# A change to a kernel

A Trainium2 kernel in raw Bass for eight cores. Each change is traced through the code before it is run; then its result is given, and at the end why.

## The inputs

From the reference program:

~~~python
D_MODEL = 1024
BATCH = 8
SEQ = 2048
DEPTH = 4
DEC_BATCH = 128
DEC_SEQ = 4
PAST_LEN = 16384
PAGE_SIZE = 128
EPS = 1e-6
N_A = (DEPTH + 1) // 2
N_B = DEPTH // 2
CHUNK = 128
D_V = 2 * D_MODEL
H_A = 8
HD_A = D_V // H_A
POOL_WINDOWS = (2, 4, 8, 16)
N_POOL_GROUPS = len(POOL_WINDOWS)
GD_B = D_MODEL // N_POOL_GROUPS
POOL_BUF = max(POOL_WINDOWS) - 1
D_FF = 2816
CONV_W = 3
kernel_name = "hybrid_gmlp_pool_convffn_step"
def setup_inputs(seed: int = 0) -> dict:
    key = jax.random.key(seed)
    ks = jax.random.split(key, 20)
    f32 = jnp.float32
    nrm = lambda k, shape, s: jax.random.normal(k, shape, f32) * s
    return {
        "x_prompt": nrm(ks[0], (BATCH, SEQ, D_MODEL), 1.0),
        "x_sample": nrm(ks[1], (DEC_BATCH, DEC_SEQ, D_MODEL), 1.0),
        "state_pool": nrm(ks[2], (N_B, DEC_BATCH, POOL_BUF, D_MODEL), 1.0),
        "state_ffn_conv": nrm(ks[3], (DEPTH, DEC_BATCH, CONV_W - 1, D_FF), 0.5),
        "norm_mix": 1.0 + nrm(ks[4], (DEPTH, D_MODEL), 0.05),
        "norm_ffn": 1.0 + nrm(ks[5], (DEPTH, D_MODEL), 0.05),
        "norm_final": 1.0 + nrm(ks[6], (D_MODEL,), 0.05),
        "w_in_a": nrm(ks[7], (N_A, D_MODEL, 2 * D_V), D_MODEL ** -0.5),
        "g_v_a": 1.0 + nrm(ks[8], (N_A, D_V), 0.05),
        "w_s_a": nrm(ks[9], (N_A, H_A, CHUNK, CHUNK), CHUNK ** -0.5),
        "b_s_a": 1.0 + nrm(ks[10], (N_A, H_A, CHUNK), 0.05),
        "w_out_a": nrm(ks[11], (N_A, D_V, D_MODEL), D_V ** -0.5),
        "w_pool_b": nrm(ks[12], (N_B, N_POOL_GROUPS, GD_B, GD_B), GD_B ** -0.5),
        "scale_b": 1.0 + nrm(ks[13], (N_B, D_MODEL), 0.1),
        "w_gate": nrm(ks[14], (DEPTH, D_MODEL, D_FF), D_MODEL ** -0.5),
        "w_val": nrm(ks[15], (DEPTH, D_MODEL, D_FF), D_MODEL ** -0.5),
        "conv_w": nrm(ks[16], (DEPTH, CONV_W, D_FF), CONV_W ** -0.5),
        "conv_b": nrm(ks[17], (DEPTH, D_FF), 0.01),
        "w_down": nrm(ks[18], (DEPTH, D_FF, D_MODEL), D_FF ** -0.5),
    }
~~~

## The kernel

This version passes the check below. Parts that the changes do not touch are left out, as marked.

~~~python
import numpy as np
from contextlib import ExitStack
import concourse.bass as bass
import concourse.mybir as mybir
from concourse.bass_utils import run_bass_kernel_spmd
F32 = mybir.dt.float32
BF16 = mybir.dt.bfloat16
I32 = mybir.dt.int32
AF = mybir.ActivationFunctionType
ALU = mybir.AluOpType
N_CORES = 8
D = 1024
# ... lines 13 to 17 left out
NG = 2
NP = 1024
NS = 32
NT = NP + NS
TB = [0, 384, 768, 1056]
TW = [384, 384, 288]
KC = 8
# ... lines 25 to 33 left out
def span(c):
    return c * 128, (128 if c < 8 else NS)
def cols(tt):
    return slice(TB[tt], TB[tt + 1])
class Job:
    def __init__(self, name, f):
        self.name = name
        self.f = f
        self.banks = ()
        self.back = ()
    def __getitem__(self, k):
        return self.f[k]
class Plan:
    def __init__(self):
        self.jobs = []
        self.value = {}
        self.num = {}
        self.ready = {}
        self.clock = 0.0
        self.later = []
        self.nlater = 0
        self.tags = set()
# ... lines 56 to 62 stand in the diff
        self.live = []
        self.head = 0
        self.pos = 0
    def up(self, sig, key=None, by=1):
        self.value[sig] = self.value.get(sig, 0) + by
        self.num[sig, key] = self.value[sig]
        return sig, self.value[sig]
    def job(self, name, cost=0.0, **f):
        j = Job(name, f)
        self.jobs.append(j)
        self.clock += cost
        return j
    def at(self, t, fn):
        self.later.append((t, self.nlater, fn))
        self.nlater += 1
        self.later.sort(key=lambda x: (x[0], x[1]))
    def after(self, d, fn):
        self.at(self.clock + d, fn)
# ... lines 81 to 93 left out
    def oldest(self):
        return min((b for b in range(8) if b not in self.held), key=lambda b: self.age[b])
    def oldest_pair(self):
        free = [p for p in PAIRS if p[0] not in self.held and p[1] not in self.held]
# ... lines 98 to 108 stand in the diff
        self.units[key] = self.stream[-1]
    def pump(self):
        while self.pos < len(self.stream):
            u = self.stream[self.pos]
# ... lines 113 to 120 left out
            u["sem"] = f"d_ring{self.pos % NRS}"
# ... lines 122 to 126 left out
            u["landed"] = self.up(u["sem"], u["key"], 16)
            self.live.append(u)
            self.pos += 1
    def ensure(self, key):
        self.pump()
        assert "off" in self.units[key], key
        return self.units[key]
    def release(self, key, signal):
        u = self.units[key]
        u["freed_by"] = signal
# ... lines 137 to 139 left out
def make_plan():
    p = Plan()
    up, after, at = p.up, p.after, p.at
# ... lines 143 to 161 left out
    def load_x(g, c):
        buf, k = ("xq", c - 3) if g == 0 and 3 <= c < 6 else ("xs", c % 3)
        p.job("load_x", g=g, c=c, buf=buf, k=k)
        up(f"d_{buf}{k}", (g, c), 16)
    def h_stat(g, tt):
        p.job("h_stat", g=g, tt=tt)
        for c in range(3 * tt, 3 * tt + 3):
            up("hsq", (g, c))
        up("hst", (g, tt))
    def h_prod(g, tt):
        p.job("h_prod", g=g, tt=tt)
        for c in range(3 * tt, 3 * tt + 3):
            up("hprod", (g, c))
    def h_mm(g, c):
        j = p.job("h_mm", 0.5, g=g, c=c)
        up("hmm", (g, c))
        p.give(j, p.oldest_pair())
        s = up("hcopy", (g, c))
        p.ready[6 * g, c // 3] = s
        p.given_back(j.banks, s)
# ... lines 182 to 184 left out
    def x_turn(g, c, banks=None, stg=False):
        j = p.job("x_turn", 1.15, g=g, c=c, stg=stg)
        s = up("xt", (g, c))
        if stg:
# ... lines 189 to 194 stand in the diff
        p.give(j, p.oldest_pair())
        if g + 1 < NG:
            up("ysq", (g, c))
        p.given_back(j.banks, up("yout", (g, c)))
# ... lines 199 to 201 left out
            up(f"d_y{c % 3}", (g, c), 16)
    def tok_stats(sid, tt, toks, groups, own):
        j = p.job("tok_stats", 0.15 * len(toks), sid=sid, tt=tt, toks=toks, groups=groups, own=own)
        up("tok", (sid, tt))
# ... lines 206 to 215 stand in the diff
            up("ssq", (sid, tt))
            box.append(b)
        def s2():
            p.job("rstd", sid=sid, tt=tt, bank=box[0])
            p.held.remove(box[0])
            p.given_back(box, up("ln", (sid, tt)))
            up("rstd", (sid, tt))
        def s3(i):
            p.job("hn", sid=sid, to=to, tt=tt, gidx=gidx, k0=2 * i)
            up("hn", (to, 2 * i, tt))
# ... lines 226 to 231 stand in the diff
            after(d0 + 3.8 + 1.6 * i, lambda i=i: s3(i))
        after(d0 + 8.6, lambda: s3(3))
    def residual(sid, dc, tt, sq, pl=None):
        up("res", (sid, dc, tt))
        if sq and 2 <= dc < 7:
            up("fold", (sid, dc - 1, tt))
        if sq:
            up("sq", (sid, dc, tt))
        if sq == "pool":
            up("xg", (sid, dc, tt))
    def pool_tile(g, l, sid, tt, done):
# ... lines 243 to 246 left out
        def stats():
            toks = [(i, c * 128, span(c)[1]) for i, c in enumerate(chunks)]
            if tt == 2:
                toks.append((3, NP - 15, 47))
            tok_stats(sid, tt, toks, [(128, 0, 3)] if tt < 2 else [(128, 0, 2), (NS, 2, 3), (47, 3, 4)], False)
            if tt == 2:
                p.job("h47", sid=sid, l=l)
                up("h47", sid)
        def z(c, h):
            jb = p.job("z", 0.45, g=g, l=l, sid=sid, tt=tt, c=c, h=h)
            up("z", (sid, c, h))
            p.give(jb, [p.oldest()])
            p.given_back(jb.banks, up("zc", (sid, c, h)))
        def hist():
# ... lines 261 to 270 left out
        def rows():
# ... lines 272 to 296 left out
    def tile_done(g, l, sid, tt, nxt):
        done = lambda: p.tags.add(("h", sid + 1, tt))
# ... lines 299 to 309 left out
        elif nxt == "ffn":
            std_norm(sid, sid + 1, tt, 4 + l, 2.5, (5, 6, 7), done)
        else:
            pool_tile(g, l + 1, sid, tt, done)
# ... lines 314 to 318 left out
    def conv_turn():
        j = p.job("conv_turn", 0.7, n=ncv[0])
        up("cvt", ncv[0])
        p.give(j, [p.oldest()])
        p.given_back(j.banks, up("as0", ncv[0]))
        ncv[0] += 1
    def conv_out(g, l, sid):
# ... lines 326 to 328 left out
        p.give(j, [p.oldest()])
        p.given_back(j.banks, up("cout", sid))
        for ci in range(3):
            up(f"d_cout{ci}", sid, 16)
    def prompt_out(l, sid):
        j = p.job("prompt_out", 0.25, l=l, sid=sid, free=("d_cout0", p.value["d_cout0"]))
        up("pro", sid)
        p.give(j, [p.oldest()])
        p.given_back(j.banks, up("proc", sid))
        up("d_cout0", ("p", sid), 16)
# ... lines 339 to 345 stand in the diff
        for ci in range(3):
            up(f"d_cin{ci}", "pvf", 16)
            up(f"d_cvb{ci}", "pvf", 16)
    def pvf_turn():
        j = p.job("pvf_turn", 0.7)
        up("pvf_t")
        p.give(j, [p.oldest()])
        p.given_back(j.banks, up("pvf"))
    def one(name, sig, by=1):
        def f():
            p.job(name)
            up(sig, None, by)
        return f
# ... lines 359 to 365 left out
    def ws_turn(sid):
        for hb in range(2):
            j = p.job("ws_turn", 0.9, sid=sid, hb=hb)
            stg_free[1] = up("ws", (sid, hb))
            p.give(j, [p.oldest()])
            p.given_back(j.banks, up("wsf", (sid, hb)))
# ... lines 372 to 486 left out
    def ffn(g, l, sid, nxt):
# ... lines 488 to 537 left out
        if nxt == "final":
# ... lines 539 to 542 left out
            if g + 1 < NG:
                def gmix_load():
# ... lines 545 to 552 left out
                def hm(c):
                    h_mm(g + 1, c)
                    if c % 3 == 2:
                        p.tags.add(("h", sid + 1, c // 3))
                after(0.4, gmix_load)
                for c in range(3):
                    after(5.0, lambda c=c: load_x(g + 1, c))
                for t in range(3):
                    after(16.0 + 18.0 * t, lambda t=t: hs(t))
                for c in range(9):
                    after(25.0 + 18.0 * (c // 3) + 3.0 * (c % 3), lambda c=c: hm(c))
        sq = {"final": "fin" if g == NG - 1 else None, "std": "std", "pool": "pool"}[nxt]
# ... lines 565 to 567 left out
        for dc, tt in order:
            u = p.ensure(("D", g, l, dc))
            jb = p.job("d", TW[tt] / 109.0, u=u, l=l, sid=sid, dc=dc, tt=tt, sq=sq)
            s = up("d", (sid, dc, tt))
            p.give(jb, [p.oldest()])
            residual(sid, dc, tt, sq)
            p.given_back(jb.banks, ("res", p.num["res", (sid, dc, tt)]))
# ... lines 575 to 577 left out
                tile_done(g, l, sid, tt, nxt)
            p.tick()
            if dc < nh and tt == 2:
                p.release(("D", g, l, dc), s)
# ... lines 582 to 625 stand in the diff
        p.job("bias_rows")
        stg_free[0] = up("brow")
    at(44.0, bias_rows)
    at(34.0, pvf_load)
    at(110.0, one("carry", "d_carry", 32))
    at(80.0, one("band_load", "d_band", 16))
    at(52.0, pvf_turn)
    sid = 0
# ... lines 634 to 642 left out
def build_program():
# ... lines 644 to 679 left out
    num, ready = plan.num, plan.ready
    def at(sig, key=None):
        return sig, num[sig, key]
    es = ExitStack()
    with es:
# ... lines 685 to 696 left out
        xT, _, _ = alloc("xT", [128, KC, NT], F32)
        ring, _, _ = alloc("ring", [128, RING // 2], BF16)
        ident, _, _ = alloc("ident", [128, 128], F32)
        identB, _, _ = alloc("identB", [128, 128], BF16)
        maskT, _, _ = alloc("maskT", [128, 128], F32)
        onesb, _, _ = alloc("onesb", [128, 128], BF16)
        epsb, _, _ = alloc("epsb", [128, 1], F32)
# ... lines 704 to 712 left out
        rstd, o_rstd, _ = alloc("rstd", [128, NT], F32)
# ... lines 714 to 716 left out
        nwt, _, _ = alloc("nwt", [128, 2], F32)
# ... lines 718 to 722 left out
        hst, _, _ = alloc("hst", [128, 3, 4], F32)
        hB, _, e_hB = alloc("hB", [128, KC, NT], BF16, cursor[0])
# ... lines 725 to 735 left out
        h47, _, e_h47 = alloc("h47", [128, KC, 47], F32, e_sqb)
# ... lines 737 to 743 left out
        xbuf = {"xs": xs, "xq": xq}
# ... lines 745 to 752 left out
        psum = es.enter_context(nc.psum_tensor("psum", [128, 4096], F32))
        def bank(b, c0=0, c1=512):
            return psum[:, b * 512 + c0: b * 512 + c1]
        def pair(b, n=1024):
            return psum[:, b * 512:b * 512 + n]
        sem = {s: es.enter_context(nc.semaphore("s_" + s)) for s in plan.value}
# ... lines 759 to 764 left out
            def wait_ge(self, sig, value):
                if self.seen.get(sig, 0) < value:
                    self.h.wait_ge(sem[sig], value)
                    self.seen[sig] = value
        def xs_slot(g, c):
            return ("xq", c - 3) if g == 0 and 3 <= c < 6 else ("xs", c % 3)
# ... lines 771 to 773 left out
        def tensor_program():
            pe = Engine(nc.tensor)
            mm, tr = nc.tensor.matmul, nc.tensor.transpose
            def bank_free(j):
                for s in j.back:
                    pe.wait_ge(*s)
            def h_mm(j):
                g, c = j["g"], j["c"]
                n = span(c)[1]
                pe.wait_ge(*at("identB"))
                pe.wait_ge(*at("hprod", (g, c)))
                bank_free(j)
                pv = pair(j.banks[0]).rearrange("p (k c) -> p k c", c=128)
                for kc in range(KC):
                    i = mm(pv[:, kc, 0:n], lhsT=ht[0:n, c % 3, kc * 128:(kc + 1) * 128], rhs=identB[0:n, 0:n], start=True, stop=True)
                i.then_inc(sem["hmm"], 1)
            def x_turn(j):
                g, c = j["g"], j["c"]
                n = span(c)[1]
                if j["stg"]:
                    src, k = stg, c % 2
                    pe.wait_ge(*at(f"d_x2{k}", (g, c)))
                else:
                    name, k = xs_slot(g, c)
                    src = xbuf[name]
                    pe.wait_ge(*at(f"d_{name}{k}", (g, c)))
                pe.wait_ge(*at("d_ident"))
                bank_free(j)
                pv = pair(j.banks[0]).rearrange("p (k c) -> p k c", c=128)
# ... lines 803 to 808 stand in the diff
                pe.wait_ge(*at("res", (j["sid"], 7, c // 3)))
                bank_free(j)
                pv = pair(j.banks[0])
                for kc in range(KC):
                    i = tr(pv[0:n, kc * 128:(kc + 1) * 128], xT[:, kc, col0:col0 + n], ident[:])
                i.then_inc(sem["yt"], 1)
            def tok_stats(j):
                sid, tt = j["sid"], j["tt"]
                pe.wait_ge(*at("ones", 0))
                pe.wait_ge(*at("fold", (sid, 5, tt)))
                pe.wait_ge(*at("sq", (sid, 7, tt)))
                bank_free(j)
                for i, t0, n in j["toks"]:
                    for kc in (5, 6, 7):
                        ins = mm(bank(j.banks[0], i, i + 1)[0:n, :], lhsT=sq_of(tt, kc, j["own"])[:, t0 - TB[tt]:t0 - TB[tt] + n],
                                 rhs=onesb[:, 0:1], start=(kc == 5), stop=(kc == KC - 1))
                ins.then_inc(sem["tok"], 1)
            def ssq(j):
                sid, tt, dcs = j["sid"], j["tt"], j["dcs"]
# ... lines 828 to 834 stand in the diff
                i.then_inc(sem["ssq"], 1)
            def pvd_turn(j):
                for n in range(4):
                    pe.wait_ge(*at(f"d_vec{n}"))
                pe.wait_ge(*at("d_ident"))
                bank_free(j)
                for kc in range(KC):
                    i = tr(bank(j.banks[0], kc * 16, kc * 16 + 11), stg[0:11, 1, kc * 128:(kc + 1) * 128], ident[0:11, 0:11])
                i.then_inc(sem["pvd_t"], 1)
            def pvf_turn(j):
# ... lines 845 to 847 left out
                bank_free(j)
                for ci, f0, nf in BLOCKS:
                    i = tr(bank(j.banks[0], f0 * 16, (f0 + nf) * 16), cin[0:nf * 16, ci, :], ident[0:nf * 16, 0:nf * 16])
                i.then_inc(sem["pvf_t"], 1)
            def conv_turn(j):
                for ci in range(3):
                    pe.wait_ge(*at(f"d_cin{ci}", j["n"]))
                bank_free(j)
                for ci, f0, nf in BLOCKS:
                    i = tr(bank(j.banks[0], f0 * 16, (f0 + nf) * 16), cin[0:nf * 16, ci, :], ident[0:nf * 16, 0:nf * 16])
                i.then_inc(sem["cvt"], 1)
            def conv_out(j):
                pe.wait_ge(*at("cst", j["sid"]))
                bank_free(j)
# ... lines 862 to 864 left out
            def prompt_out(j):
                pe.wait_ge("mT", num["mTt", (j["sid"], 2)])
# ... lines 867 to 869 left out
            def ws_turn(j):
                pe.wait_ge(*at("d_ws", j["sid"]))
                pe.wait_ge(*at("d_ident"))
# ... lines 873 to 887 left out
            def v(j):
                c, h = j["c"], j["h"]
                col0, n = span(c)
# ... lines 891 to 914 left out
            def s(j):
                sid, c, jj = j["sid"], j["c"], j["j"]
                k = c % 2
                pe.wait_ge(*at("ones", 0))
# ... lines 919 to 969 left out
            def d(j):
                dc, tt = j["dc"], j["tt"]
                w = wview(j["u"])
                pe.wait_ge("mT", num["mTt", (j["sid"], tt)])
# ... lines 974 to 982 left out
            def z(j):
                sid, tt, c, h = j["sid"], j["tt"], j["c"], j["h"]
                col0, n = span(c)
# ... lines 986 to 990 left out
                for q in range(2):
                    for cc in range(2):
                        kc = 4 * h + 2 * q + cc
                        i = mm(bank(j.banks[0], q * 256, (q + 1) * 256)[0:n, :], lhsT=hB[:, kc, col0:col0 + n], rhs=w[:, kc, :], start=(cc == 0), stop=(cc == 1))
                i.then_inc(sem["z"], 1)
            def hist(j):
# ... lines 997 to 1002 left out
                i.then_inc(sem["hist"], 1)
            def rows(j):
                pe.wait_ge(*at("h47", j["sid"]))
                bank_free(j)
                b = j.banks[0]
                for kc in range(KC):
                    i = tr(psum[0:47, b * 512 + kc * 128:b * 512 + (kc + 1) * 128], h47[:, kc, :], ident[:])
                i.then_inc(sem["rows"], 1)
            def po(j):
# ... lines 1012 to 1017 left out
                elif g > 0:
# ... lines 1019 to 1030 left out
                        mms.append((256, NS, wpv[:, 2 * gi + cc, (ec % 2) * 128:(ec % 2 + 1) * 128], pmB[:, 2 * gi + cc, :]))
                pe.wait_ge(*at("d_band"))
                pe.wait_ge(*at("zc", (sid, c0 + 2, ec // 4)))
                bank_free(j)
# ... lines 1035 to 1041 stand in the diff
                if j.name in work:
                    work[j.name](j)
        def scalar_program():
            a = Engine(nc.scalar)
            act = nc.scalar.activation
            squared = [("hsq", 0)]
            def junk_free():
                a.wait_ge(*squared[0])
            def ident_load(j):
                nc.scalar.dma_start(out=ident[:], in_=c_ident).then_inc(sem["d_ident"], 16)
# ... lines 1052 to 1059 stand in the diff
                    a.wait_ge(*at(f"d_{name}{k}", (g, c)))
                    junk_free()
                    act(out=junk[0:n, :], in_=xbuf[name][0:n, k, :], func=AF.Square, scale=1.0 / 32, accum_out=hst[0:n, 0, i:i + 1]).then_inc(sem["hsq"], 1)
                    squared[0] = at("hsq", (g, c))
            def h_mm(j):
                g, c = j["g"], j["c"]
                col0, n = span(c)
                a.wait_ge(*at("hmm", (g, c)))
                pv = pair(j.banks[0]).rearrange("p (k c) -> p k c", c=128)
                act(out=hB[:, :, col0:col0 + n], in_=pv[:, :, 0:n], func=AF.Copy).then_inc(sem["hcopy"], 1)
            def x_turn(j):
# ... lines 1071 to 1078 stand in the diff
                    n = span(c)[1]
                    a.wait_ge(*at("yt", (g, c)))
                    if c >= 4:
                        a.wait_ge(*at("yout", (g, c - 4)))
                    junk_free()
                    squared[0] = at("ysq", (g, c))
                    act(out=junk[0:n, :], in_=pair(j.banks[0])[0:n, :], func=AF.Square, scale=1.0 / 32, accum_out=vstat[0:n, c % 4, 0:1]).then_inc(sem["ysq"], 1)
            def rstd_(j):
# ... lines 1087 to 1089 left out
                a.wait_ge(*at("ones", 1))
                a.wait_ge(*at("ssq", (sid, tt)))
                act(out=rstd[:, cols(tt)], in_=bank(j["bank"], 0, TW[tt]), func=AF.Ln, bias=epsb[:, 0:1], scale=1.0 / D).then_inc(sem["ln"], 1)
                a.wait_ge(*at("ln", (sid, tt)))
                act(out=rstd[:, cols(tt)], in_=rstd[:, cols(tt)], func=AF.Exp, scale=-0.5).then_inc(sem["rstd"], 1)
            def square(sid, dc, tt, out):
                a.wait_ge(*at("res", (sid, dc, tt)))
                act(out=out, in_=xT[:, dc, cols(tt)], func=AF.Square).then_inc(sem["sq"], 1)
            def o(j):
                square(j["sid"], j["dc"], j["tt"], hB[:, j["dc"], cols(j["tt"])])
            def d(j):
                sid, dc, tt, sq = j["sid"], j["dc"], j["tt"], j["sq"]
                if sq in ("std", "fin"):
                    square(sid, dc, tt, hB[:, dc, cols(tt)])
                elif sq == "pool":
# ... lines 1105 to 1108 left out
                    act(out=hB[:, dc, cols(tt)], in_=xT[:, dc, cols(tt)], func=AF.Copy, scale=pvd[:, dc, j["l"] + 1:j["l"] + 2]).then_inc(sem["xg"], 1)
            def po(j):
                square(j["psid"], j["ec"], j["tt"], hB[:, j["ec"], cols(j["tt"])])
            def z(j):
                sid, tt, c, h = j["sid"], j["tt"], j["c"], j["h"]
                col0, n = span(c)
# ... lines 1115 to 1123 left out
            def hist(j):
                a.wait_ge(*at("hist", j["sid"]))
                act(out=pmB[:, :, :], in_=bank(j.banks[0], 0, KC * NS).rearrange("p (k c) -> p k c", c=NS), func=AF.Copy).then_inc(sem["pmB"], 1)
            def rows(j):
# ... lines 1128 to 1130 left out
                a.wait_ge(*at("rows", sid))
                act(out=stg[0:47, 1, :], in_=pair(j.banks[0])[0:47, :], func=AF.Copy, scale=nws[0:47, 2, 3:4]).then_inc(sem["rowc"], 1)
# ... lines 1133 to 1135 left out
            def conv_turn(j):
# ... lines 1137 to 1163 left out
            def v(j):
# ... lines 1165 to 1174 left out
                act(out=junk[0:n, :], in_=vsb[0:n, hs], func=AF.Square, scale=DV ** -0.5, accum_out=vstat[0:n, c % 2, h:h + 1]).then_inc(sem["vsq"], 1)
# ... lines 1176 to 1182 left out
            def v_samp(j):
# ... lines 1184 to 1190 left out
                act(out=junk[:, 0:512], in_=vsb[:, 0:512], func=AF.Square, scale=DV ** -0.5, accum_out=vstat[:, 0, 0:1]).then_inc(sem["vsq"], 1)
            def conv(j):
# ... lines 1193 to 1195 left out
                if ("fold", (sid - 1, 5, 2)) in num:
# ... lines 1197 to 1203 left out
                elif tt == 0:
                    act(out=bank(b, 0, 2), in_=ident[:, 0:2], func=AF.Copy, scale=0.0)
# ... lines 1206 to 1212 left out
                act(out=cb[:, cu, 0:nt], in_=cb[:, cu, 0:nt], func=AF.Silu).then_inc(sem["silu"], 1)
            def cst_(j):
                sid = j["sid"]
                a.wait_ge(*at("cb", (sid, 65)))
# ... lines 1217 to 1223 stand in the diff
                if j.name == "z":
                    last_z[0] = num["zc", (j["sid"], j["c"], j["h"])]
                if j.name in work:
                    work[j.name](j)
        def vector_program():
            v = Engine(nc.vector)
            tt_, ts_, stt, cp = nc.vector.tensor_tensor, nc.vector.tensor_scalar, nc.vector.scalar_tensor_tensor, nc.vector.tensor_copy
# ... lines 1231 to 1237 left out
            def rsqrt(n, k):
                x, y, t = vstat[0:n, k, 2:3], vstat[0:n, k, 3:4], nwt[0:n, 0:1]
                settle()
                step(ts_(out=y.bitcast(I32), in0=x.bitcast(I32), scalar1=-0.5, scalar2=float(0x5F3759DF), op0=ALU.mult, op1=ALU.add))
                for c in (-3.0, -12.0, -768.0):
# ... lines 1243 to 1245 left out
                    step(stt(out=y, in0=t, scalar=c, in1=y, op0=ALU.add, op1=ALU.mult))
                settle()
                return ts_(out=y, in0=y, scalar1=-1.0 / 8192, scalar2=None, op0=ALU.mult)
            def newton(bf, w):
                x, t, y = (bf[:, i, 0:w] for i in range(3))
                settle()
                step(ts_(out=y.bitcast(I32), in0=x.bitcast(I32), scalar1=-0.5, scalar2=float(0x5F3759DF), op0=ALU.mult, op1=ALU.add))
                for c in (-3.0, -12.0, -768.0):
# ... lines 1254 to 1258 left out
                    step(stt(out=y, in0=t, scalar=c, in1=y, op0=ALU.add, op1=ALU.mult))
                settle()
                return ts_(out=y, in0=y, scalar1=-1.0 / 8192, scalar2=None, op0=ALU.mult)
            def identB_(j):
                v.wait_ge(*at("d_ident"))
                cp(out=identB[:], in_=ident[:]).then_inc(sem["identB"], 1)
            def h_stat(j):
                g, tt = j["g"], j["tt"]
                v.wait_ge(*at("hsq", (g, 3 * tt + 2)))
                step(ts_(out=hst[:, 0, 0:3], in0=hst[:, 0, 0:3], scalar1=EPS, scalar2=None, op0=ALU.add))
                newton(hst, 3).then_inc(sem["hst"], 1)
            def h_prod(j):
                g, tt = j["g"], j["tt"]
                v.wait_ge(*at("hst", (g, tt)))
                v.wait_ge(*at("d_gmix", g))
                for i, c in enumerate(range(3 * tt, 3 * tt + 3)):
                    n = span(c)[1]
                    name, k = xs_slot(g, c)
# ... lines 1277 to 1282 stand in the diff
                pv = pair(j.banks[0])[0:n, :]
                if g + 1 < NG:
                    k = c % 4
                    v.wait_ge(*at("ysq", (g, c)))
                    step(ts_(out=vstat[0:n, k, 2:3], in0=vstat[0:n, k, 0:1], scalar1=EPS, scalar2=None, op0=ALU.add))
# ... lines 1288 to 1298 left out
                stt(out=out, in0=pv, scalar=rs, in1=gfin[0:n, :], op0=ALU.mult, op1=ALU.mult).then_inc(sem["yout"], 1)
            def tok_stats(j):
                sid, tt = j["sid"], j["tt"]
                v.wait_ge(*at("msm0"))
                if j["own"] is False and tt > 0:
                    v.wait_ge(*at("zc", (sid, 3 * tt - 1, 1)))
                v.wait_ge(*at("tok", (sid, tt)))
                for n, c0, c1 in j["groups"]:
                    i = ts_(out=nws[0:n, 0, c0:c1], in0=bank(j.banks[0], c0, c1)[0:n, :], scalar1=1.0 / D, scalar2=EPS, op0=ALU.mult, op1=ALU.add)
                i.then_inc(sem["tokin"], 1)
                v.wait_ge(*at("tokin", (sid, tt)))
                newton(nws, j["groups"][-1][2]).then_inc(sem["nws"], 1)
            def hn(j):
                tt, to = j["tt"], j["to"]
                v.wait_ge(*at("pvd"))
                v.wait_ge(*at("rstd", (j["sid"], tt)))
                for kc in (j["k0"], j["k0"] + 1):
                    stt(out=hB[:, kc, cols(tt)], in0=xT[:, kc, cols(tt)], scalar=pvd[:, kc, j["gidx"]:j["gidx"] + 1], in1=rstd[:, cols(tt)],
                        op0=ALU.mult, op1=ALU.mult).then_inc(sem["hn"], 1)
            def add(sid, dc, tt, b):
                tt_(out=xT[:, dc, cols(tt)], in0=bank(b, 0, TW[tt]), in1=xT[:, dc, cols(tt)], op=ALU.add).then_inc(sem["res"], 1)
            def fold(sid, dc, tt, where, fin):
                acc = fold_acc(tt, fin)
                mine = sq_of(tt, dc, where)
                v.wait_ge(*at("sq", (sid, dc, tt)))
                if dc == 1:
                    i = tt_(out=acc, in0=sq_of(tt, 0, where), in1=mine, op=ALU.add)
                else:
                    v.wait_ge(*at("fold", (sid, dc - 1, tt)))
                    i = tt_(out=acc if dc < 5 else mine, in0=mine, in1=acc, op=ALU.add)
                i.then_inc(sem["fold"], 1)
            def o(j):
                sid, dc, tt = j["sid"], j["dc"], j["tt"]
                if j["again"]:
                    v.wait_ge(*at("xT", (1, 3 * tt + 2)))
                v.wait_ge(*at("o", (sid, dc, tt)))
                add(sid, dc, tt, j.banks[0])
                if 2 <= dc < 7:
                    fold(sid, dc - 1, tt, True, False)
            def d(j):
                sid, dc, tt, sq = j["sid"], j["dc"], j["tt"], j["sq"]
                v.wait_ge(*at("d", (sid, dc, tt)))
                add(sid, dc, tt, j.banks[0])
                if sq and 2 <= dc < 7:
                    fold(sid, dc - 1, tt, sq != "pool", sq == "fin")
            def h47_(j):
                T0 = NP - 15
                v.wait_ge(*at("res", (j["sid"], 7, 2)))
                tt_(out=h47[:, :, :], in0=xT[:, :, T0:NT], in1=pvd[:, :, j["l"]:j["l"] + 1].broadcast_to([128, KC, 47]), op=ALU.mult).then_inc(sem["h47"], 1)
            def po(j):
                ec, tt, jj = j["ec"], j["tt"], j["j"]
                v.wait_ge(*at("po", (j["sid"], ec, tt)))
                stt(out=xT[:, ec, cols(tt)], in0=bank(j.banks[0], 0, TW[tt]), scalar=pvd[:, ec, 9 + jj:10 + jj], in1=xT[:, ec, cols(tt)],
                    op0=ALU.mult, op1=ALU.add).then_inc(sem["res"], 1)
            def pvd_turn(j):
                v.wait_ge(*at("pvd_t"))
                cp(out=pvd[:, :, 0:11], in_=bank(j.banks[0], 0, 128).rearrange("p (k c) -> p k c", c=16)[:, :, 0:11]).then_inc(sem["pvd"], 1)
            def pvf_turn(j):
# ... lines 1357 to 1366 left out
            def sel_(j):
# ... lines 1368 to 1372 left out
                cp(out=sel[:, 1:4, :], in_=sel[:, 0, :].unsqueeze(1).broadcast_to([128, 3, 32])).then_inc(sem["sel"], 1)
# ... lines 1374 to 1401 left out
            def stat_samp(j):
                sid = j["sid"]
                v.wait_ge(*at("samp", sid))
                ts_(out=vstat[:, 0, 2:3], in0=bank(j.banks[0], 0, 1), scalar1=EPS, scalar2=None, op0=ALU.add).then_inc(sem["sampin"], 1)
# ... lines 1406 to 1418 left out
            def s(j):
                sid, c = j["sid"], j["c"]
                col0, n = span(c)
                v.wait_ge(*at("gelu", (sid, 15, c // 3)))
                v.wait_ge(*at("s", (sid, c)))
                if c < 8:
                    s_in, uv = psum[:, DV:2 * DV].rearrange("p (a b) -> p a b", b=128), UB[:, :, col0:col0 + n]
                else:
                    s_in = psum[:, DV:2 * DV].rearrange("p (u x) -> p u x", x=512)[:, :, 0:4 * NS].rearrange("p u (q t) -> p u q t", t=NS)
                    uv = UB[:, :, col0:col0 + n].rearrange("p (u q) t -> p u q t", q=4)
                tt_(out=uv, in0=s_in, in1=uv, op=ALU.mult).then_inc(sem["su"], 1)
            def conv(j):
# ... lines 1431 to 1436 left out
                step(stt(out=c, in0=bank(b, 1, 1 + npr), scalar=w[1], in1=c, op0=ALU.mult, op1=ALU.add))
                settle()
                i0 = stt(out=c, in0=bank(b, 0, npr), scalar=w[0], in1=c, op0=ALU.mult, op1=ALU.add)
# ... lines 1440 to 1443 left out
                step(stt(out=cv, in0=ASb[:, fc, :, 1:5], scalar=w[1], in1=cv, op0=ALU.mult, op1=ALU.add))
                settle()
                stt(out=cv, in0=ASb[:, fc, :, 0:4], scalar=w[0], in1=cv, op0=ALU.mult, op1=ALU.add)
                cp(out=convhist[:, l, fc, :], in_=bank(b, npr, npr + 2)).then_inc(sem["conv"], 1)
            def prod(j):
                sid, i, fc, tt = j["sid"], j["i"], j["fc"], j["tt"]
                nt, cu = TW[tt], i % 4
# ... lines 1451 to 1457 stand in the diff
                if j.name in work:
                    work[j.name](j)
        def gpsimd_program():
            q = Engine(nc.gpsimd)
            dma = nc.gpsimd.dma_start
            def start(j):
                nc.gpsimd.memset(onesb[:], 1.0).then_inc(sem["ones"], 1)
                nc.gpsimd.memset(epsb[:], EPS).then_inc(sem["ones"], 1)
                nc.gpsimd.memset(hst[:], 1.0).then_inc(sem["ones"], 1)
# ... lines 1467 to 1475 stand in the diff
                    q.wait_ge(*u["freed"])
                src = weights[u["name"]][u["idx"]].rearrange("(k p) f -> p k f", p=128)[:, :, u["c0"]:u["c0"] + u["cw"]]
                dma(out=wview(u), in_=src).then_inc(sem[u["sem"]], 16)
# ... lines 1479 to 1487 left out
            work = dict(start=start, wload=wload, hist_load=hist_load, setup_pool=setup_pool, band_load=band_load)
            for j in plan.jobs:
                if j.name in work:
                    work[j.name](j)
        def sync_program():
            sp = Engine(nc.sync)
# ... lines 1494 to 1496 left out
            def load_x(j):
                g, c, k = j["g"], j["c"], j["k"]
                if g == 0 and c >= 6:
                    sp.wait_ge(*plan.units["U", 0, 0, 0]["landed"])
                    sp.wait_ge(*at("xt", (0, c - 6)))
                elif g > 0 and c < 3:
                    sp.wait_ge("mT", num["mTt", (5, 2)])
                    sp.wait_ge(*at("cvo", 5))
                elif g > 0:
# ... lines 1506 to 1514 stand in the diff
                    dma(out=stg[a:b, 1, :], in_=src).then_inc(sem[f"d_vec{i}"], 16)
            def x_load(j):
                g, c = j["g"], j["c"]
                sp.wait_ge(*j["free"])
                dma(out=stg[0:span(c)[1], c % 2, :], in_=x_rows(g, c)).then_inc(sem[f"d_x2{c % 2}"], 16)
            def y_turn(j):
                g, c = j["g"], j["c"]
                n = span(c)[1]
                dst = y_prompt[g * NP + c * 128:g * NP + c * 128 + 128, :] if c < 8 else y_sample[g * NS:(g + 1) * NS, :]
                sp.wait_ge(*at("yout", (g, c)))
# ... lines 1525 to 1528 left out
            def rows(j):
                jj, sq0 = j["j"], j["g"] * 8
                sp.wait_ge(*at("rowc", j["sid"]))
# ... lines 1532 to 1534 left out
            def conv_load(j):
                r0, n = j["g"] * 16, j["n"]
                if n > 0:
                    sp.wait_ge(*at("cvt", n - 1))
                else:
                    sp.wait_ge(*at("pvf_t"))
                for ci, f0, nf in BLOCKS:
                    dma(out=cin[0:nf * 16, ci, :], in_=state_ffn[j["l"], r0:r0 + 16, f0 * 128:(f0 + nf) * 128].rearrange("r (f c) -> f r c", c=128)).then_inc(sem[f"d_cin{ci}"], 16)
            def conv_out(j):
                r0 = j["g"] * 16
                sp.wait_ge(*at("cout", j["sid"]))
                for ci, f0, nf in BLOCKS:
                    dma(out=conv_sample[j["l"], r0:r0 + 16, f0 * 128:(f0 + nf) * 128].rearrange("r (f c) -> f r c", c=128), in_=cout[0:nf * 16, ci, :]).then_inc(sem[f"d_cout{ci}"], 16)
            def prompt_out(j):
                sp.wait_ge(*at("proc", j["sid"]))
# ... lines 1550 to 1562 left out
                    dma(out=stg[32 * n:32 * n + 1, 0, 512:576].rearrange("o (j h i) -> o j h i", h=8, i=4),
                        in_=b_s_a.rearrange("j (h i) -> j h i", i=128)[:, :, 0:4].unsqueeze(0)).then_inc(sem[f"d_bias{4 + n}"], 16)
            def mask_load(j):
                dma(out=maskT[:], in_=c_maskT).then_inc(sem["d_mask"], 16)
# ... lines 1567 to 1573 stand in the diff
            def ws_load(j):
                sp.wait_ge(*j["free"])
                dma(out=stg[:, 1, :].rearrange("p (h j) -> p h j", j=128), in_=w_s_a[j["j"]].rearrange("h i j -> i h j")).then_inc(sem["d_ws"], 16)
            def msm_load(j):
                sid = j["sid"]
                sp.wait_ge(*at("msm0"))
                if ("msmp", sid - 3) in num:
                    sp.wait_ge(*at("msmp", sid - 3))
                sp.wait_ge(*at("wsf", (sid, 1)))
                for s in range(8):
                    dma(out=msmf[4 * s:4 * s + 4, :, 4 * s:4 * s + 4], in_=wsf[0:4, :, 0:4]).then_inc(sem["d_msm"], 16)
            def v_out(j):
                sr0 = j["g"] * NS
                sp.wait_ge(*at("vout", j["sid"]))
                for u in range(4):
                    dma(out=gmlp_v[j["j"], sr0:sr0 + NS, u * 512:(u + 1) * 512], in_=stg[32 * u:32 * u + 32, 0, 0:512]).then_inc(sem["d_vout"], 16)
            def gfin_load(j):
                sp.wait_ge(*at("hn", (j["sid"], 7, 2)))
                dma(out=gfin[:], in_=norm_final[0].partition_broadcast(128)).then_inc(sem["d_gfin"], 16)
            work = dict(load_x=load_x, gmix_load=gmix_load, vec_load=vec_load, x_load=x_load, y_turn=y_turn, rows=rows, conv_load=conv_load, conv_out=conv_out,
                        prompt_out=prompt_out, pvf_load=pvf_load, carry=carry, bias_load=bias_load, mask_load=mask_load, gvb_load=gvb_load, ws_load=ws_load,
                        msm_load=msm_load, v_out=v_out, gfin_load=gfin_load)
            for j in plan.jobs:
                if j.name in work:
                    work[j.name](j)
            for s, total in plan.value.items():
                if s.startswith("d_"):
                    sp.wait_ge(s, total)
# ... lines 1602 to 1607 left out
def _consts():
    ident = np.eye(128, dtype=np.float32)
# ... lines 1610 to 1629 left out
def make_in_maps(inputs, n_cores=N_CORES):
    f = lambda a: np.ascontiguousarray(np.asarray(a, dtype=np.float32))
    ident, maskT, band = _consts()
# ... lines 1633 to 1644 left out
    sp = f(inputs["state_pool"]); sf = f(inputs["state_ffn_conv"])
# ... lines 1646 to 1654 left out
def assemble(results, n_cores=N_CORES):
# ... lines 1656 to 1661 left out
    cp = np.stack(g("ffn_conv_prompt"), axis=1)
# ... lines 1663 to 1669 left out
~~~

## The check

Each version is built for the chip and then run in the instruction-level simulator with its race detector on. The run must end, and the outputs must be finite and agree with the reference within bounds. A version can fail by a data race, a semaphore race, a deadlock, NaN or inf, wrong values, a read of memory that it has not written, or a refusal by the build. The simulator fills memory that was never written with NaN and refuses most reads of bytes that still belong to an earlier tile.

## Change 1, to the kernel above

~~~diff
--- before.py
+++ after.py
@@ -56,7 +56,7 @@
         self.age = [0] * 8
         self.ages = 0
         self.held = set()
-        self.bank_back = [None] * 8
+        self.bank_back = [()] * 8
         self.units = {}
         self.stream = []
         self.retired = []
@@ -98,11 +98,11 @@
         return min(free, key=lambda p: max(self.age[p[0]], self.age[p[1]]))
     def give(self, j, banks):
         j.banks = tuple(banks)
-        j.back = tuple(self.bank_back[b] for b in banks if self.bank_back[b] is not None)
+        j.back = tuple(s for b in banks for s in self.bank_back[b])
         self.touch(*banks)
-    def given_back(self, banks, signal):
+    def given_back(self, banks, *signals):
         for b in banks:
-            self.bank_back[b] = signal
+            self.bank_back[b] = signals
         self.touch(*banks)
     def unit(self, key, name, idx, c0, cw, nk):
         self.stream.append(dict(key=key, name=name, idx=idx, c0=c0, cw=cw, nk=nk, nb=nk * cw * 2))
@@ -189,6 +189,11 @@
             stg_free[c % 2] = s
         p.give(j, banks or p.oldest_pair())
         p.given_back(j.banks, up("xT", (g, c)))
+    def x_in(g, c):
+        j = p.job("x_in", 1.15, g=g, c=c)
+        up("xt", (g, c))
+        p.give(j, p.oldest_pair())
+        p.given_back(j.banks, up("xT", (g, c)), up("xsq", (g, c)))
     def y_turn(g, c, sid):
         j = p.job("y_turn", 1.7, g=g, c=c, sid=sid, free=stg_free[c % 2] if g + 1 < NG else None)
         up("yt", (g, c))
@@ -206,10 +211,10 @@
         p.give(j, [p.oldest()])
         p.given_back(j.banks, up("tokin", (sid, tt)))
         up("nws", (sid, tt))
-    def std_norm(sid, to, tt, gidx, d0, dcs, done):
+    def norm_steps(sid, to, tt, gidx, dcs, done, src=None):
         box = []
         def s1():
-            j = p.job("ssq", 0.16 * len(dcs), sid=sid, tt=tt, dcs=dcs)
+            j = p.job("ssq", 0.16 * len(dcs), sid=sid, tt=tt, dcs=dcs, src=src or ("sq", p.num["sq", (sid, 7, tt)]))
             b = p.oldest()
             p.held.add(b)
             p.give(j, [b])
@@ -226,6 +231,9 @@
             p.ready[to, tt] = up("hn", (to, 2 * i + 1, tt))
             if i == 3:
                 done()
+        return s1, s2, s3
+    def std_norm(sid, to, tt, gidx, d0, dcs, done, src=None):
+        s1, s2, s3 = norm_steps(sid, to, tt, gidx, dcs, done, src)
         after(d0, s1)
         after(d0 + 1.5, s2)
         for i in range(3):
@@ -339,7 +347,7 @@
     def pvd_turn():
         j = p.job("pvd_turn", 0.0)
         stg_free[1] = up("pvd_t")
-        p.give(j, [7])
+        p.give(j, [p.oldest()])
         p.given_back(j.banks, up("pvd"))
     def pvf_load():
         p.job("pvf_load")
@@ -582,44 +590,37 @@
     p.job("start")
     for k in range(3):
         up("ones", k)
+    up("warm")
     for c in range(3):
         load_x(0, c)
     one("ident_load", "d_ident", 16)()
-    p.job("gmix_load", g=0, sid=0)
-    up("d_gmix", 0, 16)
+    p.job("vec_load")
+    for i in range(4):
+        up(f"d_vec{i}", None, 16)
     for c in range(3, 6):
         load_x(0, c)
     p.pump()
-    p.job("vec_load")
-    for i in range(4):
-        up(f"d_vec{i}", None, 16)
-    one("identB", "identB")()
-    h_stat(0, 0)
-    h_prod(0, 0)
-    h_stat(0, 1)
-    for c in range(3):
-        h_mm(0, c)
-    h_prod(0, 1)
-    for c in range(6):
-        x_turn(0, c)
+    def x_norm(tt):
+        return ("x", 0), 0, tt, 0
+    def x_src(tt):
+        return "xsq", p.num["xsq", (0, 3 * tt + 2)]
+    def first_tag(tt):
+        return lambda: p.tags.add(("h", 0, tt))
+    for tt in range(2):
+        for c in range(3 * tt, 3 * tt + 3):
+            x_in(0, c)
+        if tt == 0:
+            pvd_turn()
+        s1, s2, s3 = norm_steps(*x_norm(tt), range(KC), first_tag(tt), x_src(tt))
+        s1()
+        s2()
+        for i in range(4):
+            s3(i)
     for c in range(6, 9):
         load_x(0, c)
-    h_mm(0, 3)
-    p.tags.add(("h", 0, 0))
-    def first_mm(c):
-        h_mm(0, c)
-        if c % 3 == 2:
-            p.tags.add(("h", 0, c // 3))
-    for c in (4, 5):
-        after(1.2 * (c - 3), lambda c=c: first_mm(c))
-    def third():
-        h_stat(0, 2)
-        h_prod(0, 2)
-    after(8.0, third)
-    for c in range(6, 9):
-        after(16.5 + 1.3 * (c - 6), lambda c=c: first_mm(c))
-        after(20.5 + 1.3 * (c - 6), lambda c=c: x_turn(0, c))
-    at(20.0, pvd_turn)
+        after(7.5 + 1.4 * (c - 6), lambda c=c: x_in(0, c))
+    after(11.0, lambda: std_norm(*x_norm(2), 0.0, range(KC), first_tag(2), x_src(2)))
+    one("identB", "identB")()
     at(22.0, one("setup_pool", "msm0", 2))
     at(30.0, bias_load)
     def bias_rows():
@@ -803,6 +804,17 @@
                 for kc in range(KC):
                     i = tr(pv[:, kc, 0:n], src[0:n, k, kc * 128:(kc + 1) * 128], ident[0:n, 0:n])
                 i.then_inc(sem["xt"], 1)
+            def x_in(j):
+                g, c = j["g"], j["c"]
+                n = span(c)[1]
+                name, k = xs_slot(g, c)
+                pe.wait_ge(*at(f"d_{name}{k}", (g, c)))
+                pe.wait_ge(*at("d_ident"))
+                bank_free(j)
+                pv = pair(j.banks[0]).rearrange("p (k c) -> p k c", c=128)
+                for kc in range(KC):
+                    i = tr(pv[:, kc, 0:n], xbuf[name][0:n, k, kc * 128:(kc + 1) * 128], ident[0:n, 0:n])
+                i.then_inc(sem["xt"], 1)
             def y_turn(j):
                 g, c = j["g"], j["c"]
                 col0, n = span(c)
@@ -828,7 +840,7 @@
                 pe.wait_ge(*at("ones", 0))
                 if len(dcs) < KC:
                     pe.wait_ge(*at("fold", (sid, 5, tt)))
-                pe.wait_ge(*at("sq", (sid, 7, tt)))
+                pe.wait_ge(*j["src"])
                 bank_free(j)
                 for dc in dcs:
                     i = mm(bank(j.banks[0], 0, TW[tt]), lhsT=onesb[:], rhs=hB[:, dc, cols(tt)], start=(dc == dcs[0]), stop=(dc == dcs[-1]))
@@ -1035,7 +1047,7 @@
                 for n, (off, wd, lt, rh) in enumerate(mms):
                     i = mm(bank(j.banks[0], off, off + wd), lhsT=lt, rhs=rh, start=(n == 0), stop=(n == len(mms) - 1), skip_group_check=True)
                 i.then_inc(sem["po"], 1)
-            work = dict(h_mm=h_mm, x_turn=x_turn, y_turn=y_turn, tok_stats=tok_stats, ssq=ssq, pvd_turn=pvd_turn, pvf_turn=pvf_turn, conv_turn=conv_turn,
+            work = dict(h_mm=h_mm, x_turn=x_turn, x_in=x_in, y_turn=y_turn, tok_stats=tok_stats, ssq=ssq, pvd_turn=pvd_turn, pvf_turn=pvf_turn, conv_turn=conv_turn,
                         conv_out=conv_out, prompt_out=prompt_out, ws_turn=ws_turn, u=u, v=v, v_samp=v_samp, stat_samp=stat_samp, s=s, o=o, gate=gate, val=val,
                         d=d, z=z, hist=hist, rows=rows, po=po)
             for j in plan.jobs:
@@ -1052,8 +1064,8 @@
             def h_stat(j):
                 g, tt = j["g"], j["tt"]
                 a.wait_ge(*at("ones", 2))
-                if (g, tt) != (0, 0):
-                    a.wait_ge(*at("hst", (g, tt - 1) if tt else (g - 1, 2)))
+                if tt > 0:
+                    a.wait_ge(*at("hst", (g, tt - 1)))
                 for i, c in enumerate(range(3 * tt, 3 * tt + 3)):
                     n = span(c)[1]
                     name, k = xs_slot(g, c)
@@ -1071,8 +1083,18 @@
                 g, c = j["g"], j["c"]
                 col0, n = span(c)
                 a.wait_ge(*at("xt", (g, c)))
+                a.wait_ge(*at("xT", (0, 8)))
                 pv = pair(j.banks[0]).rearrange("p (k c) -> p k c", c=128)
                 act(out=xT[:, :, col0:col0 + n], in_=pv[:, :, 0:n], func=AF.Copy).then_inc(sem["xT"], 1)
+            def x_in(j):
+                g, c = j["g"], j["c"]
+                col0, n = span(c)
+                a.wait_ge(*at("xt", (g, c)))
+                pv = pair(j.banks[0]).rearrange("p (k c) -> p k c", c=128)
+                act(out=hB[:, :, col0:col0 + n], in_=pv[:, :, 0:n], func=AF.Square).then_inc(sem["xsq"], 1)
+            def start(j):
+                a.wait_ge(*at("ones", 1))
+                act(out=nwt[:, 0:1], in_=epsb[:, 0:1], func=AF.Ln).then_inc(sem["warm"], 1)
             def y_turn(j):
                 g, c = j["g"], j["c"]
                 if g + 1 < NG:
@@ -1217,7 +1239,7 @@
                 a.wait_ge(*at("mT", (sid, 64)))
                 act(out=cst[:, :].rearrange("p (f s r) -> p f s r", s=8, r=2), in_=ASb[:, :, :, 4:6], func=AF.Copy).then_inc(sem["cst"], 1)
             last_z = [0]
-            work = dict(ident_load=ident_load, h_stat=h_stat, h_mm=h_mm, x_turn=x_turn, y_turn=y_turn, rstd=rstd_, o=o, d=d, po=po, z=z, hist=hist, rows=rows,
+            work = dict(start=start, ident_load=ident_load, h_stat=h_stat, h_mm=h_mm, x_turn=x_turn, x_in=x_in, y_turn=y_turn, rstd=rstd_, o=o, d=d, po=po, z=z, hist=hist, rows=rows,
                         zl=zl_copy, conv_turn=conv_turn, conv_out=conv_out, prompt_out=prompt_out, bias_rows=bias_rows, u=u, v=v, vstat=vstat_, v_samp=v_samp,
                         conv=conv, prod=prod, cst=cst_)
             for j in plan.jobs:
@@ -1277,6 +1299,12 @@
                     if c >= 3:
                         v.wait_ge(*at("hmm", (g, c - 3)))
                     stt(out=ht[0:n, i, :], in0=xbuf[name][0:n, k, :], scalar=hst[0:n, 2, i:i + 1], in1=gmix[0:n, :], op0=ALU.mult, op1=ALU.mult).then_inc(sem["hprod"], 1)
+            def x_in(j):
+                g, c = j["g"], j["c"]
+                col0, n = span(c)
+                v.wait_ge(*at("xt", (g, c)))
+                pv = pair(j.banks[0]).rearrange("p (k c) -> p k c", c=128)
+                cp(out=xT[:, :, col0:col0 + n], in_=pv[:, :, 0:n]).then_inc(sem["xT"], 1)
             def y_turn(j):
                 g, c = j["g"], j["c"]
                 n = span(c)[1]
@@ -1451,7 +1479,7 @@
                 v.wait_ge(*at("val", (sid, i)))
                 v.wait_ge(*at("silu", (sid, i)))
                 tt_(out=mT[:, fc, cols(tt)], in0=cb[:, cu, 0:nt], in1=bank(j["bank"], 0, nt), op=ALU.mult).then_inc(sem["mT"], 1)
-            work = dict(identB=identB_, h_stat=h_stat, h_prod=h_prod, y_turn=y_turn, tok_stats=tok_stats, hn=hn, o=o, d=d, h47=h47_, po=po, pvd_turn=pvd_turn,
+            work = dict(identB=identB_, x_in=x_in, h_stat=h_stat, h_prod=h_prod, y_turn=y_turn, tok_stats=tok_stats, hn=hn, o=o, d=d, h47=h47_, po=po, pvd_turn=pvd_turn,
                         pvf_turn=pvf_turn, ws_turn=ws_turn, sel=sel_, spread=spread, vb=vb_, vstat=vstat_, vb_samp=vb_samp, stat_samp=stat_samp, v_out=v_out,
                         s=s, conv=conv, prod=prod)
             for j in plan.jobs:
@@ -1467,9 +1495,7 @@
             def wload(j):
                 u = j["u"]
                 if u["key"] == ("U", 0, 0, 0):
-                    q.wait_ge(*at("d_xs2", (0, 2)))
-                elif u["key"] == ("U", 0, 0, 1):
-                    q.wait_ge(*at("d_xq2", (0, 5)))
+                    q.wait_ge(*at("d_xq1", (0, 4)))
                 elif u["key"] == ("U", 0, 0, 2):
                     q.wait_ge(*plan.units["U", 0, 0, 1]["landed"])
                 if u["freed"]:
@@ -1506,9 +1532,8 @@
                     sp.wait_ge(*at("hprod", (g, c - 3)))
                 dma(out=xbuf[j["buf"]][0:span(c)[1], k, :], in_=x_rows(g, c)).then_inc(sem[f"d_{j['buf']}{k}"], 16)
             def gmix_load(j):
-                if j["g"] > 0:
-                    sp.wait_ge(*at("rows", 4))
-                    sp.wait_ge(*at("po", (4, 7, 2)))
+                sp.wait_ge(*at("rows", 4))
+                sp.wait_ge(*at("po", (4, 7, 2)))
                 dma(out=gmix[:], in_=norm_mix[0].partition_broadcast(128)).then_inc(sem["d_gmix"], 16)
             def vec_load(j):
                 for i, (src, a, b) in enumerate(((norm_mix, 0, 4), (norm_ffn, 4, 8), (norm_final, 8, 9), (scale_b, 9, 11))):
@@ -1567,7 +1592,7 @@
             def gvb_load(j):
                 sid = j["sid"]
                 if sid == 6 or sid == 0:
-                    sp.wait_ge(*at("hmm", (0, 5)))
+                    sp.wait_ge(*at("xt", (0, 5)))
                 if sid > 0:
                     sp.wait_ge(*at("d", (sid - 1, 7, 2)))
                 dma(out=gvb[:], in_=g_v_a[j["j"]].partition_broadcast(128)).then_inc(sem["d_gvb"], 16)
~~~

### Trace

1. Hunks in order.
 - `bank_back`, `give`, `given_back`: a bank can now carry several release signals.
 - Plan `x_in`: a pair of banks, one `xt`, then `xT` and `xsq` both given back.
 - `norm_steps` split from `std_norm`; `ssq` gets `src`.
 - `pvd_turn`: bank 7 becomes the oldest bank.
 - Prologue: `warm`, vec_load earlier, no `gmix_load` for g=0, x_in plus feature-major norm in place of h_stat/h_prod/h_mm/x_turn for g=0.
 - PE `x_in`: eight transposes from xs/xq into a pair. PE `ssq` waits `j["src"]`.
 - ACT: `h_stat` wait changed; `x_turn` waits `xT` (0,8); `x_in` squares PSUM into hB; `start` writes nwt.
 - DVE `x_in`: copies the same PSUM pair into xT.
 - wload waits, gmix_load waits and the gvb_load wait altered.

2. Bank signals. Every old caller passes one signal, which becomes a 1-tuple, and the empty tuple replaces None. `x_in` passes two, so the next PE user of the pair waits for both the DVE copy and the ACT square. PE overwriting either reader is closed by `for s in j.back: pe.wait_ge(*s)`.

3. First trips of banks, assuming PAIRS are adjacent even/odd banks (its line is left out). All ages are 0. x_in 0, 1, 2 take (0,1), (2,3), (4,5). pvd_turn takes 6 and ssq tt=0 takes 7, released by `ln`. x_in 3, 4, 5 return to (0,1), (2,3), (4,5), waiting on xT and xsq of chunks 0, 1, 2. ssq tt=1 takes the oldest, bank 6, whose back is `pvd`. So it carries no signal of chunks 3 to 5.

4. Does `xT` suffer a semaphore race, with DVE incrementing for g=0 and ACT for g=1? DVE makes 1 to 9. The ACT `x_turn` of g=1 first does `a.wait_ge(*at("xT", (0, 8)))`, value 9, so 10 comes only after 9. Closed there.

5. hB. ACT squares chunks 0 to 2 into `hB[:, :, 0:384]`. PE ssq waits xsq=3 and reads all eight kc. ACT Ln waits `ssq`, Exp waits `ln`, and DVE hn waits `rstd` before overwriting hB. The read and the write-after-write are both ordered by that chain.

6. Now xT in hn. The line is `stt(out=hB[:, kc, cols(tt)], in0=xT[:, kc, cols(tt)], ...)`, with waits `v.wait_ge(*at("pvd"))` and `v.wait_ge(*at("rstd", ...))`. What orders it after the DVE copy `cp(out=xT[:, :, col0:col0 + n], ...)`?
 Formerly xT for an std_norm came through `res`, then ACT's square waiting on `res`, then `sq`, `ssq`, `rstd`, so rstd implied that the DVE write had completed. Here `src` is `xsq`, which ACT raises after waiting only on `xt`. Nothing in xsq, ssq, ln, rstd depends on DVE's xT.

7. tt=0 by hand. DVE order: x_in 0, 1, 2, then the pvd copy, then hn. hn waits pvd=1, raised by a DVE instruction behind the three copies. The kernel elsewhere counts a later DVE increment as covering earlier DVE work (tok_stats puts `i.then_inc` on the last group alone). So tt=0 is covered by the pvd wait.

8. tt=1 by hand. DVE order: eight hn of tt=0, then x_in 3, 4, 5 (xT increments 4, 5, 6), then hn of tt=1. The pvd wait is already recorded in `seen` and emits nothing, and pvd precedes x_in 3 anyway. rstd for tt=1 follows ssq, which follows xsq=6 and bank 6's pvd. PE's x_in 5 waited xT=3 for its banks, not xT=6. So the first hn reads `xT[:, 0, 384:768]` with no wait on xT 4, 5 or 6. The copy of chunk 5 writes columns 640 to 767 just ahead of it in the queue.

9. Does queue order on DVE close it? The Trainium skill's Vector engine page says the drain does not make a same-engine read-after-write safe: a tail of a just-written tile was read stale without a semaphore. The same page says one intervening DVE op removed it in that measurement, but for chunk 5 the next op is hn itself. In practice the rstd chain takes time, yet time is not an order for a race detector. The code treats DVE to DVE as needing waits: h47 on DVE waits `res` raised by DVE, fold waits `fold`, tok_stats waits `tokin`, and newton uses `settle()`. hn has none for xT. This is an unordered write and read of the same SBUF bytes.

10. tt=2. x_in 6 to 8 are scheduled at +7.5 to +10.3 and the norm at +11.0, so `x_src(2)` finds its key. hn again lacks an xT wait; intervening jobs depend on left-out lines.

11. PSUM pair read by two engines. After `xt`, ACT reads `pv[:, :, 0:n]` for the square and DVE reads the same pair for the copy, each waiting only on `xt`. In y_turn, by contrast, DVE waits `ysq`. The skill's PSUM page says ScalarE and VectorE reads of one bank and quadrant collide, reads against reads included. Whether this detector reports read against read cannot be told from the code; if it does, the finding is of the same class and even earlier, at chunk 0.

12. nwt. ACT's `start` writes nwt column 0 after `ones`=2, which also covers the epsb memset. DVE's rsqrt uses nwt much later, behind later ACT signals such as rstd, so this is ordered.

13. Removed waits. xs slots of g=0 are now read only by PE, and load_x 6 to 8 wait `xt` (0, c-6), which covers that reader. gvb_load's wait `xt` (0,5) covers the xq readers. gmix is loaded only for g=1, and h_prod waits `at("d_gmix", g)` with g=1. h_stat for (1,0) has no earlier newton left to wait for, and the memset is covered by `ones`=3. pvd_turn reads stg after all four `d_vec` waits.

14. Legality. The transposes are fp32 into fp32 PSUM, 1024 columns over two banks with each 128-wide block inside one bank. ACT PSUM to bf16 SBUF and DVE PSUM to fp32 SBUF are allowed. Nothing new is allocated.

15. Weighing. No deadlock, missing key or wrong operand shows in the printed lines. The unordered xT write and hn read on DVE for tt=1 is present on every schedule, and the simultaneous PSUM reads add to the same class. The forecast is a data race; the main doubt is whether the detector counts same-engine accesses, which the many own-semaphore waits suggest it does.

Verdict before the run: it fails with a data race (chance of passing: 20 in 100).

### Result

The version failed with a data race.

~~~text
PsumBankConflict: PSUM bank conflict (core 0): DVE READ(psum) and the earlier Activation READ(psum) both use PSUM bank 0, partitions 0-31, and nothing orders them: the earlier instruction is Activation instruction #3 and engine DVE is only synchronized with Activation instructions through #0.
Prior Instruction I-21702 : ACT Activation out=[dt.bfloat16@hB_70_set:[[8448, 128], [1056, 8], [1, 128]]] in=[dt.float32@psum_set:[[4096, 128], [1, 1024]], 0, 1, 0] func=ActivationFunctionType.Square  update:S[s_xsq]++1
Current Instruction I-26917 : DVE TensorCopy out=[dt.float32@xT_43_set:[[8448, 128], [1056, 8], [1, 128]]] in=[dt.float32@psum_set:[[4096, 128], [1, 1024]]]  update:S[s_xT]++1
~~~

## Trying a fix

Step 11: Activation #3 is ACT `x_in`'s Square, the DVE TensorCopy is its `cp`, both reading bank 0. Making ACT wait for `xT` orders them and also carries `xT` through `xsq` and `rstd` to `hn`, the gap of steps 6 and 8.

~~~diff
--- before.py
+++ after.py
@@ -1092,4 +1092,5 @@
                 a.wait_ge(*at("xt", (g, c)))
                 pv = pair(j.banks[0]).rearrange("p (k c) -> p k c", c=128)
+                a.wait_ge(*at("xT", (g, c)))
                 act(out=hB[:, :, col0:col0 + n], in_=pv[:, :, 0:n], func=AF.Square).then_inc(sem["xsq"], 1)
             def start(j):
~~~

Each square now follows the DVE copy of its chunk, so the two bank reads are ordered and `rstd` implies `xT`. All engines walk one job list, and DVE's `x_in` waits only for `xt`, so no cycle appears. No count or space changes. The remaining risk is a second fault hidden by this early stop, chiefly in buffers whose earlier `hmm` or `hprod` waits disappeared and whose other users are left out. Chance of passing: 80 in 100.

The patched version passed the check.

The run confirms that one wait in ACT's `x_in` satisfies the detector; the patched version was not run on a chip. The patch cures both orderings, since `hn` for tt=1 now follows `xT` 6 through `xsq`, `ssq`, `ln` and `rstd`. It gives up the overlap of copy and square within a chunk, on both banks of the pair. The forecast's remark on hidden buffer faults was a guess at left-out users; none was reported.

## Why change 1 failed

The deciding rule is stated by the message and by the Trainium skill's PSUM page: two engines on one bank and quadrant conflict, reads against reads included. A common wait on the producer, here `xt`, orders neither reader after the other. Before the change the pair had one reader: in `x_turn` and `h_mm` of g=0, ACT alone read the banks.

A chip can be harmed where the two reads overlap in time: the PSUM page reports an error status and mostly wrong data for colliding reads, the ScalarE-with-VectorE pairing among those measured. This kernel on a chip is not run.

The trace in hindsight. The forecast was right, but mainly by another cause. Step 15 ranked first "The unordered xT write and hn read on DVE for tt=1"; the reported pair is step 11's. Step 11 had the cause and the rule, yet left open whether the detector reports read against read; the result settles that it does.

Step 8's missing wait is in the printed code; the failing run stopped earlier, so whether the detector would report it is not shown. The patched version closes it without a wait in `hn`. Step 6's "Nothing in xsq, ssq, ln, rstd depends on DVE's xT" is too wide: for tt=1 the bank waits of step 8 already carried `xT` up to 3 into `xsq`. What was missing was `xT` 4 to 6, the tile's own copies.

Step 3 assumed PAIRS, whose line is left out; step 10 left tt=2 to unprinted jobs. Step 14's "Nothing new is allocated" holds for SBUF and PSUM only: `sem` is built from `plan.value`, so `warm` and `xsq` are two new semaphores, which played no part in the failure.

To carry over. When a change gives one PSUM result to two reading engines, check that a wait orders the readers per bank and quadrant; a shared wait on the producer does not. The rule is wider than this case: any two accesses by different engines to one bank and quadrant need an order, reads against reads and different bytes included.
